# A change to a kernel

A Trainium2 kernel in raw Bass. Each change is traced through the code before it is run; then its result is given, and at the end why.

## The inputs

From the reference program:

~~~python
D_MODEL = 1024
BATCH = 1
SEQ = 256
DEPTH = 1
MOBA_HEADS = 8
HEAD_DIM = 64
MOBA_WIDTH = MOBA_HEADS * HEAD_DIM
MOBA_BLOCK = 256
MOBA_TOPK = 3
MOBA_Q_CHUNK = 32
ROPE_THETA = 500000.0
ROPE_DIM = HEAD_DIM // 4
RWKV_HEADS = 8
RWKV_WIDTH = RWKV_HEADS * HEAD_DIM
RWKV_DECAY_LORA = 64
RWKV_AAA_LORA = 64
RWKV_GATE_LORA = 128
RWKV_SHIFT_WIDTH = 3 * RWKV_WIDTH + RWKV_DECAY_LORA + RWKV_AAA_LORA + RWKV_GATE_LORA
GN_EPS = 64e-5
IN_SIZES = (MOBA_WIDTH, MOBA_WIDTH, MOBA_WIDTH, RWKV_SHIFT_WIDTH, 2 * D_MODEL)
IN_WIDTH = sum(IN_SIZES)
PEER_HEADS = 8
PEER_NKEYS = 128
PEER_EXPERTS = PEER_NKEYS * PEER_NKEYS
PEER_QDIM = 256
PEER_HALF = PEER_QDIM // 2
PEER_TOPK = 16
PEER_CHUNK = 128
RMS_EPS = 1e-6
NEG_INF = -1e30
NSA_HEADS = 8
NSA_KV_HEADS = 2
NSA_GROUP = NSA_HEADS // NSA_KV_HEADS
NSA_HEAD_DIM = 128
CMP_BLOCK = 32
CMP_STRIDE = 16
CMP_HIDDEN = 256
SEL_BLOCK = 64
SEL_TOPK = 16
WINDOW = 512
NSA_Q_BLOCK = 64
MLA_HEADS = 8
MLA_Q_RANK = 384
MLA_KV_RANK = 256
def setup_inputs(seed=0):
    out = dict(first_inputs(seed))
    for name, value in second_inputs(seed + 1).items():
        if name != "x":
            out[name + "_2"] = value
    return out
def setup_inputs(seed=0):
    import zlib
    import numpy as np
    out = dict(_drawn_inputs(seed))
    spreads = {}
    factors = {'b_ada': 3.548,
     'norm1_g': 5.045,
     'q_norm_g': 8.0,
     'k_norm_g': 8.0,
     'rwkv_w2': 6.459,
     'rwkv_k_k': 32.446,
     'rwkv_k_a': 4.026,
     'rwkv_ln_g': 22.42,
     'rwkv_ln_b': 58.282,
     'norm2_g': 3.846,
     'b_ada_2': 3.708,
     'attn_norm_2': 8.0,
     'ffn_norm_2': 14.9,
     'nsa_q_norm_2': 8.0,
     'nsa_kc_norm_2': 91.175,
     'nsa_ks_norm_2': 8.0,
     'nsa_kw_norm_2': 8.0,
     'cmp_k_pe_2': 5.174,
     'mla_cq_norm_2': 8.0,
     'mla_ckv_norm_2': 8.0,
     'mla_q_norm_2': 8.0,
     'mla_k_norm_2': 8.0,
     'b_conv_2': 33.562,
     'cmp_v_pe_2': 6.534}
    for name, (base, spread) in spreads.items():
        noise = np.random.default_rng([zlib.crc32(name.encode()), seed]).standard_normal(out[name].shape)
        drawn = base * np.exp(spread * noise) if base else spread * noise
        out[name] = __import__('jax').numpy.asarray(drawn.astype(out[name].dtype))
    for name, factor in factors.items():
        out[name] = (out[name] * factor).astype(out[name].dtype)
    return out
~~~

## The kernel

This version passes the check below. Parts that the changes do not touch are left out, as marked.

~~~python
from contextlib import ExitStack
import numpy as np
import concourse.bass as bass
from concourse import mybir
F32 = mybir.dt.float32
F32R = mybir.dt.float32r
I32 = mybir.dt.int32
U32 = mybir.dt.uint32
ALU = mybir.AluOpType
ACT = mybir.ActivationFunctionType
AX = mybir.AxisListType.X
P = 128
S = 256
D = 1024
KT = D // P
# ... lines 16 to 24 left out
NK = 128
# ... lines 26 to 28 left out
CB, CS = 32, 16
NCMP = S // CS - CB // CS + 1
MLH = 8
FT = 2816 // P
PHASES = [("w_in", 42), ("proj", 8), ("w_out", 8), ("wq", 16), ("peer", 2 * NK),
          ("w_in2", 43), ("uq", 6), ("uk", 4), ("uv", 4), ("cmp_k", 8), ("cmp_v", 8), ("cmp_w2", 1),
          ("w_o", 8), ("ffn", 3 * FT)]
FIRST = {}
_n = 0
for _name, _count in PHASES:
    FIRST[_name] = _n
    _n += _count
TILES = _n
COUNT = dict(PHASES)
WIDTH = {"cmp_w2": 512, "uq": 768, "uk": 512, "uv": 512}
RINGED = ["w_in", "proj", "w_out", "wq", "w_in2", "uq", "uk", "uv", "w_o"]
RING0 = {}
_n = 0
for _name in RINGED:
    RING0[_name] = _n
    _n += COUNT[_name]
SLOTS = 6
# ... lines 51 to 57 stand in the diff
AHALF = D // 2
COLS = [("norm1_g", 8), ("norm2_g", 8), ("attn_norm_2", 8), ("ffn_norm_2", 8),
        ("b_ada", 48), ("b_ada_2", 48), ("rwkv_mu", 14), ("rwkv_w0", 4), ("rwkv_a0", 4), ("rwkv_k_k", 4),
        ("rwkv_k_a", 4), ("rwkv_r_k", 4), ("rwkv_ln_g", 4), ("rwkv_ln_b", 4), ("q_norm_g", 1), ("k_norm_g", 1),
        ("nsa_q_norm_2", 1), ("nsa_ks_norm_2", 1), ("nsa_kw_norm_2", 1), ("nsa_kc_norm_2", 1),
# ... lines 63 to 88 left out
def shape_constants():
# ... lines 90 to 113 left out
    def table(width):
        half = width // 2
# ... lines 116 to 134 left out
def build_layer_pair(nc, a):
    with ExitStack() as ctx:
# ... lines 137 to 145 left out
        part = sb("part", [P, 4])
        mod2 = sb("mod2", [P, ADA * KT])
        with ExitStack() as plain:
            def plain_sb(name, shape):
                return plain.enter_context(nc.sbuf_tensor(name, shape, F32))
            wring = plain_sb("wring", [P, SLOTS, D])
# ... lines 152 to 164 left out
        def col(name, i=0, n=1):
            return cols[:, COL[name] + i:COL[name] + i + n]
# ... lines 167 to 176 left out
        zs = r0["zs"].rearrange("p (m t) -> p m t", m=14)
# ... lines 178 to 180 left out
        rA, _ = region(arena, 11776, [("qk", 2048), ("vtok", 1024), ("select1", NS1)])
# ... lines 182 to 184 left out
        qk = rA["qk"].rearrange("p (m t) -> p m t", m=8)
        vtok = rA["vtok"].rearrange("p (b f) -> p b f", b=TT)
        crow = rA["crow"]
        aring = rA["aring"].rearrange("p (s n) -> p s n", s=ASLOTS)
        zraw = arena[:, 7680:7680 + 14 * 257].rearrange("p (m t) -> p m t", m=14)
# ... lines 190 to 271 left out
        landed = [sem(f"landed{i}") for i in range(SLOTS)]
        tile_done = sem("tile_done")
        ring_free = sem("ring_free")
        alanded = [sem(f"alanded{i}") for i in range(ASLOTS)]
        ada_used = sem("ada_used")
# ... lines 277 to 281 left out
        half_landed, half_free, half_kept = sem("half_landed"), sem("half_free"), sem("half_kept")
        slot_of = lambda n: n % SLOTS
        count_at = lambda n: 16 * (n // SLOTS + 1)
        class Steps:
            def __init__(self, eng, s):
                self.eng, self.s, self.n = eng, s, 0
            def did(self, ins):
                ins.then_inc(self.s, 1)
                self.n += 1
                return self.n
            def settle(self):
                self.eng.wait_ge(self.s, self.n)
            def then(self, ins):
                self.did(ins)
                self.settle()
        def blocks(slot, k, width=128, at=0):
            return wring[:, slot, at + k * width:at + (k + 1) * width]
        def ring_tiles(pe, name, body):
            first, count, ring0 = FIRST[name], COUNT[name], RING0[name]
            def one(slot, bk, landing, ring_n):
                pe.wait_ge(landed[slot], landing)
                if ring_n is not None:
                    pe.wait_ge(ring_free, ring_n)
                body(slot, bank[bk]).then_inc(tile_done, 1)
# ... lines 306 to 321 left out
        def ring_tiles_split(pe, name, k0=None, k1=None):
# ... lines 323 to 325 left out
            def one(k, i=0):
                n = first + k
                pe.wait_ge(lo_ready, SLOTS * i + nth_split[n])
                pe.wait_ge(ring_free, SLOTS * i + (ring0 + k - BANKS + 1))
                split8(pe, bank[(ring0 + k) % BANKS][:, 0:S], n).then_inc(tile_done, 1)
# ... lines 331 to 341 left out
        def lo_phase(eng, name, k0=None, k1=None):
            k0 = SKIP.get(name, 0) if k0 is None else k0
            k1 = COUNT[name] if k1 is None else k1
            first, rounds = FIRST[name], (k1 - k0) // SLOTS
            with eng.Fori(0, rounds) as i:
                for n in range(first + k0, first + k0 + SLOTS):
                    tile_lo(eng, n, SLOTS * i + nth_split[n])
            for n in range(first + k0 + rounds * SLOTS, first + k1):
                tile_lo(eng, n, nth_split[n])
# ... lines 351 to 358 left out
        nth_split = {n: i + 1 for i, n in enumerate(split_tiles)}
        def act_hi(act, n, landing, used):
            act.wait_ge(landed[n % SLOTS], landing)
            if used is not None:
                act.wait_ge(tile_done, used)
            act.copy(whi[:, n % HSLOTS, :], wring[:, n % SLOTS, :]).then_inc(hi_ready, 1)
        def tile_lo(eng, n, upper):
            eng.wait_ge(hi_ready, upper)
            eng.tensor_tensor(wlo[:, n % SLOTS, :], wring[:, n % SLOTS, :], whi[:, n % HSLOTS, :].bitcast(F32),
                              ALU.subtract).then_inc(lo_ready, 1)
# ... lines 369 to 393 left out
        def tile_wait(eng, name, k):
            eng.wait_ge(tile_done, FIRST[name] + k + 1)
# ... lines 396 to 402 left out
        def norm_act(act, n, rt):
            act.wait_ge(ss_ready, n + 1)
            act.activation(rt, bank[3][:, 0:S], ACT.Sqrt, scale=1.0 / D, bias=col("eps")).then_inc(rt_ready, 1)
# ... lines 406 to 411 left out
        def norm_shift(dve, n, shift):
            for k in range(KT):
                dve.tensor_scalar(xn[:, k, :], xn[:, k, :], gsc[:, n, k:k + 1], modc(shift, k),
                                  ALU.mult, ALU.add).then_inc(xn_ready, 1)
# ... lines 416 to 419 left out
        def x_rest(eng, n):
            for k in range(0, KT, 2):
                eng.wait_ge(x_hi, KT * n + k + 2)
                eng.tensor_tensor(xlo[:, k:k + 2, :], xn[:, k:k + 2, :], xboth[:, k:k + 2, 0, :].bitcast(F32),
                                  ALU.subtract).then_inc(x_lo, 1)
# ... lines 425 to 438 left out
        def att_pe(pe, jobs):
# ... lines 440 to 448 left out
            def turn(j):
# ... lines 450 to 476 left out
        def att_act(act, jobs):
            def exps(j):
                n, buf = j["n"], j["buf"]
# ... lines 480 to 488 left out
            def copy(j):
                n, buf = j["n"], j["buf"]
# ... lines 491 to 500 left out
        def att_dve(dve, v, jobs):
            def maxima(j):
                n, buf, mask = j["n"], j["buf"], j["masks"][j["kind"]]
# ... lines 504 to 506 left out
                o, mx = (n % 2) * 384, buf["mx"][:, 4 * (n % 3):4 * (n % 3) + 4]
                for b, (at, w) in enumerate(spans(j)):
                    ins = dve.tensor_tensor_reduce(buf["sm"][:, o + at:o + at + w], bank[n % 2][:, at:at + w],
                                                   mask[:, at:at + w], j["scale"], -3e38,
                                                   ALU.add, ALU.max, mx[:, b:b + 1])
                v.then(ins)
                dve.tensor_scalar(mx[:, 2:4], mx[:, 0:2], -1.0, None, ALU.mult).then_inc(a_max, 1)
            def reciprocals(j):
# ... lines 515 to 518 left out
                s = j["buf"]["sm2"][:, 8 * (n % 3):8 * (n % 3) + 8]
                if j["gate"] is None:
                    dve.reciprocal(s[:, 4:6], s[:, 0:2]).then_inc(a_rec, 1)
                else:
                    v.then(dve.reciprocal(s[:, 2:4], s[:, 0:2]))
# ... lines 524 to 529 left out
        def att_pool(pool, jobs):
            for j in jobs:
                n, buf = j["n"], j["buf"]
                pool.wait_ge(a_rec, n + 1)
                o = (n % 3) * 384
# ... lines 535 to 541 stand in the diff
        qr = rM["qn"].rearrange("p (m t) -> p m t", m=8)
        moba_jobs = [dict(n=h, group=h, first=True, last=True, kind="causal", scale=MD ** -0.5, gate=None,
                          q=[qr[:, h // 2, :]], k=[kz[:, h, :]], M=128, buf=att1,
                          v=lambda b, h=h: vtok[:, b, (h // 2) * 128:(h // 2) * 128 + 128],
                          rows=(lo, hi)[h % 2], out=om[(lo, hi)[h % 2], h // 2, :], masks=dict(causal=c1["causal"]))
# ... lines 547 to 551 left out
        def sp_ada(sp):
            sp.dma_start(crow, a["crow"][0:1, :].to_broadcast([P, D])).then_inc(crow_loaded, 16)
            for t in range(2 * KT):
                if t == ASLOTS:
                    sp_loads(sp)
                if t >= ASLOTS:
# ... lines 558 to 583 stand in the diff
                sp.wait_ge(tile_done, freed)
                sp.dma_start(wring[:, slot, 0:w], a["w"][n][:, 0:w]).then_inc(landed[slot], 16)
            rounds = count // SLOTS if count >= 2 * SLOTS else 0
            if rounds:
                with sp.Fori(0, rounds) as i:
# ... lines 589 to 592 left out
        def sp_peer(sp):
            def tile(n, i=0):
                sp.wait_ge(tile_done, SLOTS * i + (n - SLOTS + 1))
                sp.dma_start(wring[:, n % SLOTS, :], a["w"][SLOTS * i + n]).then_inc(landed[n % SLOTS], 16)
            def half(u, i):
                sp.wait_ge(half_free, 3 * i + (u + 1))
                sp.dma_start(rG["half"], a["ada2"][3 * i + u]).then_inc(half_landed, 16)
            def back(j):
                if j < 3:
                    sp.wait_ge(h_stored[j % 3], 16 * ((EARLY - 1 - j % 3) // 3 + 1))
# ... lines 603 to 605 left out
            for n in range(P0, P0 + SLOTS):
                tile(n)
            for j in range(EARLY):
                sp.wait_ge(h_early, j + 1)
                sp.dma_start(spill[j], ge[:, j % 3, :]).then_inc(h_stored[j % 3], 16)
                tile(P0 + j + SLOTS)
            for j in range(3):
                back(j)
            for j in range(EARLY - 1):
# ... lines 615 to 631 stand in the diff
        def dve_ada(dve, n):
            dve.wait_ge(alanded[n % ASLOTS], 16 * (n // ASLOTS + 1))
            src = aring[:, n % ASLOTS, :]
            dve.tensor_tensor_reduce(src, src, crow, 1.0, 0.0, ALU.mult, ALU.add, mod[:, n:n + 1]).then_inc(ada_used, 1)
        def dve_add_bias(dve, v, lo_m, hi_m):
            v.then(dve.tensor_tensor(mod[:, lo_m:hi_m], mod[:, lo_m:hi_m],
                                     cols[:, COL["b_ada"] + lo_m:COL["b_ada"] + hi_m], ALU.add))
        def dve_gsc(dve, v, n):
            gain = ("norm1_g", "norm2_g", "attn_norm_2", "ffn_norm_2")[n]
            v.then(dve.scalar_tensor_tensor(gsc[:, n, :], modc(3 * n + 1, 0, KT), 1.0, col(gain, 0, KT),
                                            ALU.add, ALU.mult))
        def pe_w_in(pe):
            pe.wait_ge(xn_ready, KT)
            for t in range(4):
                pe.wait_ge(landed[t], 16)
                if t >= BANKS:
                    pe.wait_ge(ring_free, t - BANKS + 1)
                matmul8_tokens(pe, bank[t % BANKS], t).then_inc(tile_done, 1)
            pe.wait_ge(x_lo, 4)
            ring_tiles_split(pe, "w_in", 4, MB_SUMS_AT)
            pe_moba_sums(pe)
            ring_tiles_split(pe, "w_in", MB_SUMS_AT, MB_GIVE_AT)
            pe_moba_give(pe)
# ... lines 655 to 661 stand in the diff
                    act_hi_of(act, "w_in", t + 2)
                tile_wait(act, "w_in", t)
                bk = bank[t % BANKS]
                if t < 4:
                    ins = act.copy(vtok[:, :, t * 128:(t + 1) * 128], bk[:, 0:S].rearrange("p (b f) -> p b f", b=TT))
                elif t < 18:
                    ins = act.copy(zraw[:, t - 4, 1:257], bk[:, 0:S])
                elif t < 26:
                    ins = act.copy(qk[:, t - 18, :], bk[:, 0:S])
                else:
                    ins = act.activation(gates[:, t - 26, :], bk[:, 0:S], ACT.Sigmoid)
# ... lines 673 to 695 stand in the diff
            v.then(dve.tensor_scalar(ang, ang, col("rope_inv"), None, ALU.mult))
            v.then(dve.tensor_scalar(kf, ang, 1.0 / (2 * np.pi), 12582912.0, ALU.mult, ALU.add))
            v.then(dve.tensor_scalar(kf, kf, 12582912.0, None, ALU.subtract))
            rest = 2 * np.pi
            for bits in (6.28125, None, 0):
                if bits is None:
                    bits = float(np.float32(np.round(rest * 2 ** 20) / 2 ** 20))
                elif bits == 0:
                    bits = float(np.float32(rest))
                v.then(dve.scalar_tensor_tensor(ang, kf, -bits, ang, ALU.mult, ALU.add))
                rest -= bits
            v.then(dve.tensor_scalar(ang, ang, float(np.float32(3.1415925)), -float(np.float32(3.1415925)),
                                     ALU.min, ALU.max))
            v.then(dve.tensor_scalar(cs, ang, -1.0, None, ALU.mult))
            v.then(dve.tensor_tensor(cs, cs, ang, ALU.min))
            dve.tensor_scalar(cs, cs, float(np.pi / 2), None, ALU.add).then_inc(trig_arg, 1)
        def act_trig(act):
            act.wait_ge(trig_arg, 1)
            act.activation(rM["sin"], rM["ang"], ACT.Sin)
# ... lines 715 to 731 stand in the diff
            dve.wait_ge(mb_rot, 1)
            for g in range(4):
                ins = dve.tensor_tensor(msq.rearrange("p (m t) -> p m t", m=8)[:, 2 * g:2 * g + 2, :],
                                        bank[3 + g][:, :].rearrange("p (m t) -> p m t", m=2), over(rM["sin"], 2),
                                        ALU.mult)
            v.then(ins)
            dve.wait_ge(zk_clear, 1)
            dve.tensor_tensor(mqn[:, 0:1024], mt1[:, 0:1024], msq[:, 0:1024], ALU.add).then_inc(mb_q, 1)
            for h, r in enumerate((lo, hi)):
                dve.tensor_tensor(kz[r, h::2, :], mt1[r, 1024:2048].rearrange("p (m t) -> p m t", m=4),
# ... lines 742 to 748 stand in the diff
                    mm = pe.matmul(bank[3][32 * g:32 * g + 32, 0:S], c1["sum_pair"][:, 32 * r:32 * r + 32],
                                   msq[:, (2 * g + r) * S:(2 * g + r + 1) * S], start=(r == 0), stop=(r == 1))
            mm.then_inc(mb_ss, 1)
        def pe_moba_give(pe):
            pe.wait_ge(mb_inv, 1)
            for g in range(4):
                for r in range(2):
                    mm = pe.matmul(bank[3 + g][:, r * S:(r + 1) * S],
                                   c1["give_pair"][32 * g:32 * g + 32, 128 * r:128 * r + 128],
                                   mrt[32 * g:32 * g + 32, 0:S], start=True, stop=True)
# ... lines 759 to 764 left out
        def pe_moba(pe):
            pe.wait_ge(ring_free, COUNT["w_in"])
            pe.wait_ge(mb_q, 3)
            att_pe(pe, moba_jobs)
        def act_moba_roots(act):
            act.wait_ge(mb_ss, 1)
            act.activation(mrt[:, 0:S], bank[3][:, 0:S], ACT.Sqrt, scale=1.0 / MD, bias=col("eps")).then_inc(mb_rt, 1)
# ... lines 772 to 798 left out
        def act_rwkv(act):
# ... lines 800 to 802 left out
            act.activation(lora_in_t[:, 1, :], zs[:, 13, :], ACT.Sigmoid).then_inc(lora_in, 1)
# ... lines 804 to 832 left out
        def dve_rwkv(dve, v):
# ... lines 834 to 843 left out
            dve.tensor_tensor(cml, cum, lw, ALU.subtract).then_inc(rw_cum, 1)
# ... lines 845 to 860 left out
                dve.tensor_tensor(ARt[r, :, 1, c], sixteen(Pc)[r], sixteen(r0["zs"][:, 0:1024])[r], ALU.mult)
                dve.tensor_tensor(BD[r, 0, :, c], sixteen(kk)[r], sixteen(t1)[r], ALU.mult)
                dve.tensor_tensor(BD[r, 1, :, c], sixteen(r0["zs"][:, 1024:2048])[r], sixteen(rR["Pinv"])[r], ALU.mult)
                ins = dve.tensor_copy(BD[r, 2, :, c], sixteen(r0["zs"][:, 2048:3072])[r])
# ... lines 865 to 876 left out
            for q in range(4):
# ... lines 878 to 883 left out
                dve.tensor_tensor(TTm[:, s, :], TTm[:, s, :], over(ident, 4), ALU.add).then_inc(t_init, 1)
# ... lines 885 to 889 left out
            def update(n):
# ... lines 891 to 896 left out
                dve.tensor_tensor(TTm[:, s, :], TTm[:, s, :], quad(bank[6 + n % 2]), ALU.add).then_inc(t_new, 1)
# ... lines 898 to 1084 left out
        def dve_proj(dve, v):
            g2v = gates.rearrange("p (k m) t -> p k m t", k=2)
            for m in range(KT):
# ... lines 1088 to 1090 left out
                dve.tensor_tensor(mix1[:, m, :], mixt[:, m % 2, 0, :], mixt[:, m % 2, 1, :], ALU.add).then_inc(ring_free, 1)
        def pe_w_out(pe):
            pe.wait_ge(ring_free, RING0["w_out"])
            ring_tiles(pe, "w_out", lambda slot, bk: matmul8(pe, bk[:, 0:S], slot, mix1))
        def dve_residual(dve, name, vec):
            for m in range(KT):
# ... lines 1097 to 1099 left out
                ins.then_inc(ring_free, 1)
            dve.wait_ge(ring_free, RING0[name] + COUNT[name])
        sc_ready, sc_copied, pick_ready, t3_turned, t3_ready = (sem("sc_ready"), sem("sc_copied"), sem("pick_ready"),
                                                                sem("t3_turned"), sem("t3_ready"))
        gate_arg, gate_exp, iota_ready = sem("gate_arg"), sem("gate_exp"), sem("iota_ready")
# ... lines 1105 to 1111 left out
        def pe_route(pe):
            pe.wait_ge(x_lo, 8)
            ring_tiles_split(pe, "wq")
            pe.wait_ge(ring_free, RING0["wq"] + COUNT["wq"])
# ... lines 1116 to 1124 left out
        def act_route(act):
# ... lines 1126 to 1128 left out
            for t in range(COUNT["wq"]):
                act_hi_of(act, "wq", t + 2)
                tile_wait(act, "wq", t)
                act.copy(qp[:, t, :], ring_bank("wq", t)[:, 0:S]).then_inc(ring_free, 1)
            for n in range(NR // 4):
# ... lines 1134 to 1147 stand in the diff
        def pe_early(pe, j, k0=0, k1=KT):
            n = P0 + j
            if k0 == 0:
                pe.wait_ge(landed[n % SLOTS], count_at(n))
                if j >= 3:
# ... lines 1153 to 1155 left out
            if k1 == KT:
                mm.then_inc(tile_done, 1)
        def act_early(act, j):
            act.wait_ge(tile_done, P0 + j + 1)
            if j >= 3:
                act.wait_ge(h_stored[j % 3], 16 * (j // 3))
            act.activation(ge[:, j % 3, :], bank[j % 3][:, 0:S], ACT.Gelu).then_inc(h_early, 1)
# ... lines 1163 to 1167 left out
        def top16(dve, v, rows):
            for values, _, row, _ in rows:
                v.did(dve.max(values[:, 0:8], row))
            v.settle()
            for values, index, row, scratch in rows:
                v.did(dve.max_index(index[:, 0:8], values[:, 0:8], row))
                v.did(dve.match_replace(scratch, values[:, 0:8], row, -3e38))
            v.settle()
            for values, _, _, scratch in rows:
                v.did(dve.max(values[:, 8:16], scratch))
            v.settle()
            for values, index, _, scratch in rows:
                v.did(dve.max_index(index[:, 8:16], values[:, 8:16], scratch))
        def dve_route(dve, v):
# ... lines 1182 to 1196 left out
            dve.tensor_tensor(gate[:, :, :], best[:, :, :], best[:, :, 0:1].to_broadcast([P, NQ, PK]), ALU.subtract)\
               .then_inc(gate_arg, 1)
# ... lines 1199 to 1229 left out
        GROUPS = S // 4
        def dve_hot(dve):
            for n in range(GROUPS):
# ... lines 1233 to 1240 left out
        def early_beside(n):
            j, k = divmod(n, KT)
            return (TURN_AFTER + j, k) if TURN_AFTER + j < EARLY else None
        def pe_gates(pe):
            for n in range(GROUPS):
# ... lines 1246 to 1252 left out
                if early_beside(n):
                    j, k = early_beside(n)
                    pe_early(pe, j, k, k + 1)
        def act_gates(act):
            for n in range(GROUPS):
                act.wait_ge(g_ready, n + 1)
                act.copy(G[:, 4 * n:4 * n + 4, :], bank[3 + n % 4][:, :].rearrange("p (t j) -> p t j", t=4))\
                   .then_inc(g_copied, 1)
                if n and early_beside(n - 1) and early_beside(n - 1)[1] == KT - 1:
                    act_early(act, early_beside(n - 1)[0])
        P0 = FIRST["peer"]
# ... lines 1264 to 1270 stand in the diff
                mm = three(pe, accs[m], n, m, Whi[:, wb, :], Wlo[:, wb, :], first and m % 2 == 0, last,
                           skip_group_check=True)
            return mm
        tok_accs = [[bank[4 + 2 * b + f] for f in range(2)] for b in range(TT)]
# ... lines 1275 to 1285 left out
        def pe_peer(pe):
            def up(j, n, split, free):
# ... lines 1288 to 1290 left out
                wide8(pe, bank[j % 3][:, :], n).then_inc(tile_done, 1)
            def down(j, n, split, weighed, first=False, last=False):
                pe.wait_ge(lo_ready, split)
                pe.wait_ge(w_ready, weighed)
                down_tokens(pe, n, j % 3, first, last).then_inc(tile_done, 1)
            def turn(j, i=0, free=True):
                n, m = u_tile(j), v_tile(j - 1)
                up(j, n, 6 * i + nth_split[n], 3 * i + (j - EARLY - 2) if free else None)
                down(j - 1, m, 6 * i + nth_split[m], 3 * i + j)
            pe.wait_ge(g_copied, GROUPS)
            pe.wait_ge(h_early, EARLY)
            for j in range(EARLY - 1):
# ... lines 1303 to 1318 left out
        def act_peer(act):
# ... lines 1320 to 1322 left out
            def weigh(j, i=0):
                act.wait_ge(w_gated, 3 * i + (j + 1))
                if j >= 3:
                    act.wait_ge(tile_done, (6 * i if j >= EARLY else 0) + (v_tile(j - 3) + 1))
                act.copy(Whi[:, j % 3, :], ge[:, j % 3, :]).then_inc(w_hi, 1)
            def turn(j, i=0, free=True):
                n = u_tile(j)
                hi(n + 2, i)
                act.wait_ge(tile_done, 6 * i + (n + 1))
                act.wait_ge(w_ready, 3 * i + (j - 2))
                act.copy(ge[:, j % 3, :], bank[j % 3][:, S:2 * S]).then_inc(h_rest, 1)
                act.wait_ge(h_summed, 3 * i + (j - EARLY + 1))
# ... lines 1335 to 1341 left out
            act.activation(rG["crow2"], rG["crow2"], ACT.Silu).then_inc(half_free, 1)
            for j in range(EARLY):
                if j > 0:
                    hi(P0 + EARLY + j + 1)
                weigh(j)
            for j in range(EARLY, EARLY + 3):
                turn(j)
            with act.Fori(0, PEER_ROUNDS - 1) as i:
                for j in range(EARLY + 3, EARLY + 6):
                    turn(j, i)
            turn(NK - 1)
            act.wait_ge(tile_done, P0 + COUNT["peer"])
# ... lines 1354 to 1356 left out
        def dve_peer(dve, v):
            def lo(n, i=0):
                if n < P0 + COUNT["peer"]:
                    tile_lo(dve, n, 6 * i + nth_split[n])
            def lower(j, i=0):
                b = j % 3
                dve.wait_ge(w_hi, 3 * i + (j + 1))
                dve.tensor_tensor(Wlo[:, b, :], ge[:, b, :], Whi[:, b, :].bitcast(F32), ALU.subtract).then_inc(w_ready, 1)
            def turn(j, i=0):
                n, b = u_tile(j), j % 3
                lo(n + 2, i)
                dve.wait_ge(h_rest, 3 * i + (j - EARLY + 1))
                dve.tensor_tensor(ge[:, b, :], bank[j % 3][:, 0:S], ge[:, b, :], ALU.add).then_inc(h_summed, 1)
                dve.wait_ge(gelu_ready, 3 * i + (j - EARLY + 1))
                g = G[:, :, 3 * i + j] if j < NK - 1 else G[:, :, j]
                dve.tensor_tensor(ge[:, b, :], ge[:, b, :], g, ALU.mult).then_inc(w_gated, 1)
                lo(n + 3, i)
                lower(j, i)
            def half(u, i, second):
# ... lines 1376 to 1384 stand in the diff
                dve.tensor_tensor(ge[:, j % 3, :], ge[:, j % 3, :], G[:, :, j], ALU.mult).then_inc(w_gated, 1)
                if j == EARLY - 1:
# ... lines 1387 to 1398 stand in the diff
            dve_add_bias(dve, v, 6 * KT, 12 * KT)
            for n in (2, 3):
                dve_gsc(dve, v, n)
            dve.wait_ge(tile_done, FIRST["peer"] + COUNT["peer"])
# ... lines 1403 to 1405 left out
            for m in range(KT):
                if m % 2 == 0:
                    dve.wait_ge(tok_turned, m // 2 + 1)
                ins = dve.scalar_tensor_tensor(hT[:, m, :], bank[m // 2][:, (m % 2) * S:(m % 2 + 1) * S], modc(5, m),
                                               hT[:, m, :], ALU.mult, ALU.add)
# ... lines 1411 to 1413 left out
        def dve_add_accs(dve, vec):
            for m in range(KT):
                ins = dve.scalar_tensor_tensor(hT[:, m, :], accs[m], modc(vec, m), hT[:, m, :], ALU.mult, ALU.add)
# ... lines 1417 to 1421 left out
        def pe_w_in2(pe):
            pe.wait_ge(xn_ready, 3 * KT)
            first, ring0 = FIRST["w_in2"], RING0["w_in2"]
            for k in range(5):
                n, r = first + k, ring0 + k
                pe.wait_ge(landed[n % SLOTS], count_at(n))
                pe.wait_ge(ring_free, r - BANKS + 1)
                matmul8_tokens(pe, bank[r % BANKS], n % SLOTS).then_inc(tile_done, 1)
# ... lines 1430 to 1439 left out
        def act_w_in2(act):
            for k in range(43):
# ... lines 1442 to 1455 left out
                ins.then_inc(ring_free, 1)
# ... lines 1457 to 1470 left out
        def dve_nsa(dve, v):
            f = r2["F2"]
            dve.wait_ge(ring_free, RING0["w_in2"] + 27)
# ... lines 1474 to 1476 left out
            dve.reciprocal(r2["rs"][:, 0:S], r2["rs"][:, 0:S]).then_inc(n_inv, 1)
# ... lines 1478 to 1498 left out
            for i, pe_name in enumerate(("cmp_k_pe", "cmp_v_pe")):
                for g in range(NG):
                    src = F2[:, 12 + 2 * i + g, :]
                    for half in range(CB // CS):
                        part = src[:, half * CS:half * CS + NCMP * CS].rearrange("p (n l) -> p l n", l=CS)
# ... lines 1504 to 1506 left out
        def dve_compressed(dve, v):
            kt = r2["cmt"][0:NCMP, 0:256].rearrange("p (g f) -> p g f", g=NG)
            st8 = r2["kst"][0:NCMP, :]
            dve.wait_ge(tile_done, FIRST["cmp_w2"] + 1)
# ... lines 1511 to 1521 left out
            dve.tensor_scalar(r2["kcT"][:, 0:30], bank[7][:, 0:30], col("nsa_kc_norm_2"), None, ALU.mult).then_inc(cm_kc, 1)
            dve.wait_ge(ring_free, RING0["w_in2"] + 43)
# ... lines 1524 to 1558 left out
        def pe_compress(pe, i, name, t0, t1):
            if i == 0 and t0 == 0:
                pe.wait_ge(cm_x, 1)
                pe.wait_ge(ring_free, RING0["uv"] + COUNT["uv"])
            for t in range(t0, t1):
                n = FIRST[name] + t
                pe.wait_ge(landed[slot_of(n)], count_at(n))
# ... lines 1566 to 1569 left out
                mm.then_inc(tile_done, 1)
        def pe_compressed(pe):
            n = FIRST["cmp_w2"]
            pe.wait_ge(landed[slot_of(n)], count_at(n))
# ... lines 1574 to 1589 left out
            mm.then_inc(tile_done, 1)
# ... lines 1591 to 1595 left out
        def act_nsa_roots(act):
            act.wait_ge(n_ss, 1)
            act.activation(r2["rs"][:, 0:S], bank[3][:, 0:S], ACT.Sqrt, scale=1.0 / 128, bias=col("eps")).then_inc(n_rt, 1)
            act.wait_ge(c_ss, 1)
            for k, n in enumerate((3, 2)):
                act.activation(crs[:, k, :], bank[4 + k][:, 0:S], ACT.Sqrt, scale=1.0 / (n * 128),
                               bias=col("eps")).then_inc(c_rt, 1)
        def act_compressed(act):
            for i, name in enumerate(("cmp_k", "cmp_v")):
                act.wait_ge(tile_done, FIRST[name] + 8)
# ... lines 1606 to 1613 left out
            act.activation(r2["kst"][0:NCMP, 2:4], r2["kst"][0:NCMP, 0:2], ACT.Sqrt, scale=1.0 / 128,
                           bias=col("eps")[0:NCMP]).then_inc(cm_rt, 1)
# ... lines 1616 to 1627 left out
        def dve_mla(dve, v):
            v.then(dve.memset(kro[:, :, :], 0.0))
            dve.wait_ge(ring_free, RING0["uq"] + 6)
            dve.tensor_tensor(sq14[:, 0:12, :], qb[:, :, :], qb[:, :, :], ALU.mult).then_inc(l_sq, 1)
            dve.wait_ge(l_rt, 1)
            dve.reciprocal(r2["rs"][:, 0:S], r2["rs"][:, 0:S]).then_inc(l_inv, 1)
# ... lines 1634 to 1642 left out
            dve.tensor_scalar(krr, F2[:, 21, :], col("mla_k_rope"), None, ALU.mult).then_inc(l_q, 1)
# ... lines 1644 to 1654 left out
            dve.wait_ge(ring_free, RING0["uk"] + 4)
# ... lines 1656 to 1659 left out
            dve.reciprocal(r2["rs"][:, 0:S], r2["rs"][:, 0:S]).then_inc(l_inv, 1)
# ... lines 1661 to 1667 left out
            dve.wait_ge(ring_free, RING0["uv"] + 4)
# ... lines 1669 to 1672 left out
            dve.tensor_tensor(oA[:, :, :], oA[:, :, :], oB[:, :, :], ALU.add).then_inc(mix_ready, 1)
# ... lines 1674 to 1733 left out
        def act_mla(act):
            for t in range(6):
                tile_wait(act, "uq", t)
                act.copy(qb[:, 2 * t:2 * t + 2, :], ring_bank("uq", t)[:, :].rearrange("p (m t) -> p m t", m=2))\
                   .then_inc(ring_free, 1)
            for t in range(4):
                tile_wait(act, "uk", t)
                act.copy(kb[:, 2 * t:2 * t + 2, :], ring_bank("uk", t)[:, :].rearrange("p (m t) -> p m t", m=2))\
                   .then_inc(ring_free, 1)
            for t in range(4):
                tile_wait(act, "uv", t)
                act.copy(vb[:, :, 2 * t:2 * t + 2, :],
                         ring_bank("uv", t)[:, :].rearrange("p (b h f) -> p b h f", b=TT, h=2)).then_inc(ring_free, 1)
            for n in range(2):
# ... lines 1748 to 1750 left out
                act.activation(r2["rs"][:, 0:S], bank[3][:, 0:S], ACT.Sqrt, scale=1.0 / 192,
                               bias=col("eps")).then_inc(l_rt, 1)
# ... lines 1753 to 1764 left out
        def pe_ffn(pe):
            pe.wait_ge(x_lo, 16)
            def up(f, i):
                for k in range(2):
                    n = up_tile(f) + k
                    pe.wait_ge(lo_ready, 6 * i + nth_split[n])
                    if k == 0 and f >= 2:
                        pe.wait_ge(f_z, 2 * i + (f - 1))
                    split8(pe, bank[f % 2][:, k * S:(k + 1) * S], n).then_inc(tile_done, 1)
            def down(f, i, first=False, last=False):
                n = down_tile(f)
                pe.wait_ge(lo_ready, 6 * i + nth_split[n])
                pe.wait_ge(f_w, 2 * i + (f + 1))
                down8(pe, n, f % 2, first, last).then_inc(tile_done, 1)
# ... lines 1779 to 1786 left out
        def act_ffn(act):
            def z(f, i):
                act.wait_ge(tile_done, 6 * i + (up_tile(f) + 2))
# ... lines 1790 to 1800 left out
            def turn(f, i=0):
# ... lines 1802 to 1820 left out
        def dve_ffn(dve, v):
# ... lines 1822 to 1826 left out
            def one(f, i):
# ... lines 1828 to 1855 left out
                if f >= 2:
                    dve.wait_ge(tile_done, 6 * i + (down_tile(f - 2) + 1))
# ... lines 1858 to 1860 left out
                dve.tensor_tensor(Wlo[:, b, :], Wf[:, b, :], Whi[:, b, :].bitcast(F32), ALU.subtract).then_inc(f_w, 1)
# ... lines 1862 to 1870 left out
            dve.wait_ge(tile_done, TILES)
# ... lines 1872 to 1929 left out
        def _(dve):
            v = Steps(dve, vdone)
            dve.wait_ge(crow_ready, 1)
            for n in range(2 * KT):
                if n == ASLOTS:
                    dve.wait_ge(loaded, 64)
                    norm_squares(dve, sq0)
                if n == 2 * KT - 4:
                    norm_scale(dve, v, 0, rtn[0])
                dve_ada(dve, n)
            dve.wait_ge(ada_used, 2 * KT)
# ... lines 1941 to 1957 stand in the diff
            dve_residual(dve, "w_out", 2)
            norm_squares(dve, nsq[1])
            norm_scale(dve, v, 1, rtn[1])
            norm_shift(dve, 1, 3)
            x_rest(dve, 1)
            lo_phase(dve, "wq")
# ... lines 1964 to 1969 left out
            x_rest(dve, 2)
            lo_phase(dve, "w_in2", SKIP["w_in2"], 27)
# ... lines 1972 to 1975 left out
            norm_scale(dve, v, 3, rtn[3])
            norm_shift(dve, 3, 9)
            x_rest(dve, 3)
            dve_ffn(dve, v)
# ... lines 1980 to 1986 stand in the diff
            pool.wait_ge(lo_ready, nth_split[FIRST["w_in2"] + 26])
            lo_phase(pool, "w_in2", 27)
            att_pool(pool, nsa_jobs + mla_jobs)
def column_tiles(w):
    k, n = w.shape
    return w.reshape(k // 128, 128, n // 128, 128).transpose(2, 1, 0, 3).reshape(n // 128, 128, k)
def pack_weights(x):
    w = np.zeros((TILES, 128, D), np.float32)
    def put(name, tiles, at=0):
        first = FIRST[name] + at
        w[first:first + len(tiles), :, :tiles.shape[2]] = tiles
    w_in = x["w_in"][0]
    put("w_in", column_tiles(np.concatenate([w_in[:, 1024:1536], w_in[:, 1536:3328], w_in[:, 0:1024], w_in[:, 3328:]], 1)))
# ... lines 2000 to 2002 left out
    u = x["peer_u"][0].reshape(NK, NK, KT, 128).transpose(1, 3, 2, 0).reshape(NK, 128, D)
    v = x["peer_v"][0].reshape(NK, NK, D).transpose(1, 0, 2)
    p0 = FIRST["peer"]
    e = EARLY
    w[p0:p0 + e] = u[:e]
    w[p0 + e:p0 + 2 * e - 1] = v[:e - 1]
    w[p0 + 2 * e - 1:p0 + 2 * NK - 1:2] = u[e:]
    w[p0 + 2 * e:p0 + 2 * NK - 1:2] = v[e - 1:-1]
    w[p0 + 2 * NK - 1] = v[-1]
# ... lines 2012 to 2034 left out
def pack_columns(x):
# ... lines 2036 to 2040 left out
    part = {n: turned(x[n]) for n, k in COLS if n in x and x[n].size == 128 * k}
# ... lines 2042 to 2051 left out
def lay_out(x):
    x = {k: np.asarray(v) for k, v in x.items()}
    keep, const1, const2 = shape_constants()
    ada = np.ascontiguousarray(x["w_ada"][0].T.reshape(6 * KT, 128, D))
# ... lines 2056 to 2078 left out
~~~

## The check

Each version is built for the chip and then run in the instruction-level simulator with its race detector on. The run must end, and the outputs must be finite and agree with the reference within bounds. A version can fail by a data race, a semaphore race, a deadlock, NaN or inf, wrong values, a read of memory that it has not written, or a refusal by the build. The simulator fills memory that was never written with NaN and refuses most reads of bytes that still belong to an earlier tile.

## Change 1, to the kernel above

~~~diff
--- before.py
+++ after.py
@@ -51,7 +51,7 @@
 BANKS = 3
 HSLOTS = 3
 SPLIT = ["w_in", "wq", "peer", "w_in2", "ffn"]
-EARLY = 31
+EARLY = 34
 SKIP = {"w_in": 4, "w_in2": 5, "peer": EARLY}
 ADA = 12
 ASLOTS = 4
@@ -535,7 +535,7 @@
                 for b, (at, w) in enumerate(spans(j)):
                     p = buf["pe"][:, o + at:o + at + w]
                     f = 8 * (n % 3) + 4 + b
-                    ins = pool.tensor_scalar(p, p, buf["sm2"][:, f:f + 1], None, ALU.mult)
+                    ins = pool.tensor_scalar(p, p, buf["sm2"][:, f:f + 1], 1.0, ALU.mult, ALU.mult)
                 ins.then_inc(a_prob, 1)
         all_rows, lo, hi = slice(0, 128), slice(0, 64), slice(64, 128)
         kz = rM["kz"].rearrange("p (h t) -> p h t", h=MH)
@@ -558,26 +558,29 @@
                     sp.wait_ge(ada_used, t - ASLOTS + 1)
                 sp.dma_start(aring[:, t % ASLOTS, :], a["ada"][t]).then_inc(alanded[t % ASLOTS], 16)
         def sp_w_in(sp):
-            def tile(t, i=0):
-                sp.wait_ge(tile_done, 12 * i + (t - SLOTS + 1))
-                sp.dma_start(wring[:, t % SLOTS, :], a["w"][12 * i + t]).then_inc(landed[t % SLOTS], 16)
-            def ada(n, i=0):
-                sp.wait_ge(ada_used, 12 * i + (n - ASLOTS + 1))
-                sp.dma_start(aring[:, n % ASLOTS, :], a["ada"][12 * i + n]).then_inc(alanded[n % ASLOTS], 16)
-            rest = 6 * KT - 2 * KT
+            def tile(t):
+                sp.wait_ge(tile_done, t - SLOTS + 1)
+                sp.dma_start(wring[:, t % SLOTS, :], a["w"][t]).then_inc(landed[t % SLOTS], 16)
+            def ada(n):
+                sp.wait_ge(ada_used, n - ASLOTS + 1)
+                sp.dma_start(aring[:, n % ASLOTS, :], a["ada"][n]).then_inc(alanded[n % ASLOTS], 16)
             for t in range(SLOTS):
                 sp.dma_start(wring[:, t, :], a["w"][t]).then_inc(landed[t], 16)
             sp.dma_start(r0["const1"], a["const1"][:, 0:NC1]).then_inc(c1_loaded, 16)
             sp.dma_start(rA["select1"], a["const1"][:, NC1:NC1 + NS1]).then_inc(c1_loaded, 16)
-            turn = 12
-            with sp.Fori(0, rest // turn) as i:
-                for u in range(turn):
-                    tile(SLOTS + u, i)
-                    ada(2 * KT + u, i)
-            for k in range(rest // turn * turn, COUNT["w_in"] - SLOTS):
-                tile(SLOTS + k)
-                if k < rest:
-                    ada(2 * KT + k)
+            for k in range(4, ADA_AHEAD + 4):
+                for n in ada_at(k):
+                    ada(n)
+            for k in range(4, 42):
+                if k + 2 < COUNT["w_in"]:
+                    tile(k + 2)
+                for n in ada_at(k + ADA_AHEAD):
+                    ada(n)
+        Z_TURNS = range(7, 21)
+        ADA_TURNS = [k for k in range(4, 42) if not (k in Z_TURNS[2:] and k % 2)]
+        ADA_AHEAD = 3
+        def ada_at(k):
+            return [2 * KT + ADA_TURNS.index(k)] if k in ADA_TURNS else []
         def sp_weights(sp, name, skip=0):
             first, count, w = FIRST[name] + skip, COUNT[name] - skip, WIDTH.get(name, D)
             def one(slot, n, freed):
@@ -615,17 +618,19 @@
                 if j + 3 < EARLY:
                     back(j + 3)
                 tile(v_tile(j) + SLOTS)
-            first, end = u_tile(EARLY), PEER_ROUNDS - 1
-            half(0, 0)
+                if j + 2 in LONE_HALVES:
+                    half(LONE_HALVES.index(j + 2), 0)
+            first, end, lone = u_tile(EARLY), PEER_ROUNDS - 1, len(LONE_HALVES)
+            half(lone, 0)
             with sp.Fori(0, end) as i:
                 for u in range(SLOTS):
                     tile(first + SLOTS + u, i)
                     if u % 2:
-                        half(u // 2 + 1, i)
+                        half(lone + u // 2 + 1, i)
             for n in range(first + SLOTS * (end + 1), P0 + 2 * NK):
                 tile(n)
                 if n >= P0 + 2 * NK - 2:
-                    half(3 * end + n - (P0 + 2 * NK - 2) + 1, 0)
+                    half(lone + 3 * end + n - (P0 + 2 * NK - 2) + 1, 0)
         def act_head(act):
             act.wait_ge(crow_loaded, 16)
             act.activation(crow, crow, ACT.Silu).then_inc(crow_ready, 1)
@@ -655,7 +660,7 @@
             ring_tiles_split(pe, "w_in", MB_GIVE_AT, MB_ROT_AT)
             pe_moba_turn(pe)
             ring_tiles_split(pe, "w_in", MB_ROT_AT, 42)
-        MB_SUMS_AT, MB_GIVE_AT, MB_ROT_AT = 31, 37, 40
+        MB_SUMS_AT, MB_GIVE_AT, MB_ROT_AT = 33, 37, 41
         def act_w_in(act):
             for t in range(42):
                 if t + 2 >= SKIP["w_in"]:
@@ -673,23 +678,19 @@
                 ins.then_inc(ring_free, 1)
                 if t == MB_SUMS_AT - 1:
                     act_moba_roots(act)
-        def pool_w_in(pool):
-            x_rest(pool, 0)
-            lo_phase(pool, "w_in")
         mb_sq, mb_ss, mb_rt, mb_qn, mb_rot, mb_q = (sem("mb_sq"), sem("mb_ss"), sem("mb_rt"), sem("mb_qn"),
                                                     sem("mb_rot"), sem("mb_q"))
         mb_inv, mb_given = sem("mb_inv"), sem("mb_given")
         trig_arg, trig = sem("trig_arg"), sem("trig")
         zk_clear = sem("zk_clear")
         msq, mrt, mqn, mt1 = rM["sq"], rM["rt"], rM["qn"], rM["t1"]
-        def dve_shift(dve, v):
-            dve.wait_ge(ring_free, 18)
-            v.then(dve.memset(zraw[:, :, 0:1], 0.0))
-            v.then(dve.tensor_tensor(zs[:, :, :], zraw[:, :, 0:S], zraw[:, :, 1:S + 1], ALU.subtract))
-            for m in range(14):
-                ins = dve.scalar_tensor_tensor(zs[:, m, :], zs[:, m, :], col("rwkv_mu", m), zraw[:, m, 1:S + 1],
-                                               ALU.mult, ALU.add)
-            v.then(ins)
+        def dve_shift_start(dve, v):
+            v.did(dve.memset(zraw[:, :, 0:1], 0.0))
+        def dve_shift(dve, v, m):
+            dve.wait_ge(ring_free, 4 + m + 1)
+            v.then(dve.tensor_tensor(zs[:, m, :], zraw[:, m, 0:S], zraw[:, m, 1:S + 1], ALU.subtract))
+            v.did(dve.scalar_tensor_tensor(zs[:, m, :], zs[:, m, :], col("rwkv_mu", m), zraw[:, m, 1:S + 1],
+                                           ALU.mult, ALU.add))
         def dve_trig(dve, v):
             ang, kf, sn, cs = rM["ang"], rM["kf"], rM["sin"], rM["cos"]
             v.then(dve.tensor_copy(ang, posi))
@@ -715,17 +716,40 @@
             act.activation(rM["cos"], rM["cos"], ACT.Sin).then_inc(trig, 1)
         def pool_moba(pool):
             pool.memset(rM["kz"], 0.0).then_inc(zk_clear, 1)
-        SHIFT_AT, MOBA_AT = 34, 42
-        def dve_moba_start(dve, v):
-            dve.wait_ge(ring_free, 26)
-            dve.tensor_tensor(msq, rA["qk"], rA["qk"], ALU.mult).then_inc(mb_sq, 1)
-            dve_trig(dve, v)
-        def dve_moba(dve, v):
+        def dve_w_in(dve, v):
+            x_rest(dve, 0)
+            dve_shift_start(dve, v)
+            v.settle()
+            for k in range(4, 42):
+                n = FIRST["w_in"] + k
+                tile_lo(dve, n, nth_split[n])
+                if k in Z_TURNS:
+                    dve_shift(dve, v, k - 7)
+                for n in ada_at(k):
+                    dve_ada(dve, n)
+                if k in (29, 30):
+                    h = k - 29
+                    dve.wait_ge(ring_free, 22 + 4 * h)
+                    dve.tensor_tensor(msq[:, 1024 * h:1024 * h + 1024], rA["qk"][:, 1024 * h:1024 * h + 1024],
+                                      rA["qk"][:, 1024 * h:1024 * h + 1024], ALU.mult).then_inc(mb_sq, 1)
+                if k == 32:
+                    dve_trig(dve, v)
+                if k == 36:
+                    dve.wait_ge(mb_rt, 1)
+                    dve.reciprocal(mrt[:, 0:S], mrt[:, 0:S]).then_inc(mb_inv, 1)
+                if k == 39:
+                    dve_moba_given(dve)
+            v.settle()
+            dve.wait_ge(ada_used, 6 * KT)
+            dve_add_bias(dve, v, 2 * KT, 6 * KT)
+            dve_gsc(dve, v, 1)
+        def dve_moba_given(dve):
             for g in range(4):
                 dve.wait_ge(mb_given, g + 1)
                 dve.scalar_tensor_tensor(mqn[:, 512 * g:512 * g + 512], rA["qk"][:, 512 * g:512 * g + 512],
                                          col(("q_norm_g", "k_norm_g")[g // 2]), bank[3 + g][:, :],
                                          ALU.mult, ALU.mult).then_inc(mb_qn, 1)
+        def dve_moba(dve, v):
             dve.wait_ge(mb_qn, 4)
             dve.wait_ge(trig, 1)
             v.then(dve.tensor_tensor(mt1.rearrange("p (m t) -> p m t", m=8), qr[:, :, :], over(rM["cos"], 8), ALU.mult))
@@ -742,7 +766,7 @@
                                   msq[r, 1024:2048].rearrange("p (m t) -> p m t", m=4), ALU.add).then_inc(mb_q, 1)
             att_dve(dve, v, moba_jobs)
         def pe_moba_sums(pe):
-            pe.wait_ge(mb_sq, 1)
+            pe.wait_ge(mb_sq, 2)
             pe.wait_ge(c1_loaded, 32)
             for r in range(2):
                 for g in range(4):
@@ -1134,14 +1158,13 @@
                 act.wait_ge(sc_ready, n + 1)
                 act.copy(sc[:, 4 * n:4 * n + 4, :], bank[3 + n % 4][:, :].rearrange("p (r n) -> p r n", r=4))\
                    .then_inc(sc_copied, 1)
-            act.wait_ge(gate_arg, 1)
             for j in range(0, EXP_AFTER):
                 act_early(act, j)
             act.wait_ge(gate_arg, 1)
             act.activation(rK["gate"], rK["gate"], ACT.Exp).then_inc(gate_exp, 1)
             for j in range(EXP_AFTER, TURN_AFTER):
                 act_early(act, j)
-        EXP_AFTER, TURN_AFTER = 21, 25
+        EXP_AFTER, TURN_AFTER = 19, 26
         h_early = sem("h_early")
         h_stored = [sem(f"h_stored{i}") for i in range(3)]
         h_back = [sem(f"h_back{i}") for i in range(3)]
@@ -1264,7 +1287,8 @@
         u_tile = lambda j: P0 + (j if j < EARLY else 2 * j - 1)
         v_tile = lambda j: P0 + (EARLY + j if j < EARLY - 1 else 2 * j + 2 if j < NK - 1 else 2 * NK - 1)
         PEER_ROUNDS = (NK - 1 - EARLY) // 3
-        assert 3 * PEER_ROUNDS == NK - 1 - EARLY == 2 * 6 * KT
+        LONE_HALVES = (12, 18, 24)
+        assert 3 * PEER_ROUNDS == NK - 1 - EARLY == 2 * 6 * KT - len(LONE_HALVES)
         accs = [bank[4 + m // 2][:, (m % 2) * S:(m % 2 + 1) * S] for m in range(KT)]
         def down8(pe, n, wb, first, last):
             for m in range(KT):
@@ -1376,9 +1400,9 @@
                 dve.wait_ge(half_landed, 48 * i + 16 * (u + 1))
                 c = rG["crow2"][:, AHALF:] if second else rG["crow2"][:, :AHALF]
                 dve.tensor_tensor_reduce(rG["half"], rG["half"], c, 1.0, 0.0, ALU.mult, ALU.add,
-                                         part[:, u:u + 1]).then_inc(half_free, 1)
+                                         part[:, u % 3:u % 3 + 1]).then_inc(half_free, 1)
                 dve.wait_ge(half_free, 3 * i + (u + 2))
-                dve.tensor_copy(mod2[:, bass.ds(3 * i + u, 1)], part[:, u:u + 1]).then_inc(half_kept, 1)
+                dve.tensor_copy(mod2[:, bass.ds(3 * i + u, 1)], part[:, u % 3:u % 3 + 1]).then_inc(half_kept, 1)
             dve.wait_ge(g_copied, GROUPS)
             for j in range(EARLY):
                 dve.wait_ge(h_back[j % 3], 16 * (j // 3 + 1))
@@ -1387,12 +1411,15 @@
                     lo(u_tile(EARLY))
                 lo(v_tile(j))
                 lower(j)
-            halves = 2 * 6 * KT
-            for start, end in ((0, PEER_ROUNDS // 2), (PEER_ROUNDS // 2, PEER_ROUNDS)):
+                if j in LONE_HALVES:
+                    half(LONE_HALVES.index(j), 0, False)
+            halves, lone = 2 * 6 * KT, len(LONE_HALVES)
+            switch = (6 * KT - lone) // 3
+            for start, end in ((0, switch), (switch, PEER_ROUNDS)):
                 with dve.Fori(start, end) as i:
                     for j in range(EARLY, EARLY + 3):
                         turn(j, i)
-                        half(j - EARLY, i, start > 0)
+                        half(lone + j - EARLY, i, start > 0)
             turn(NK - 1)
             dve.wait_ge(half_kept, halves)
             v.then(dve.tensor_tensor(mod[:, 6 * KT:], mod2[:, 0:6 * KT], mod2[:, 6 * KT:], ALU.add))
@@ -1941,17 +1968,7 @@
             dve_add_bias(dve, v, 0, 2 * KT)
             dve_gsc(dve, v, 0)
             norm_shift(dve, 0, 0)
-            for n in range(2 * KT, 6 * KT):
-                if n == SHIFT_AT:
-                    dve_shift(dve, v)
-                if n == MOBA_AT:
-                    dve_moba_start(dve, v)
-                dve_ada(dve, n)
-            dve.wait_ge(mb_rt, 1)
-            dve.reciprocal(mrt[:, 0:S], mrt[:, 0:S]).then_inc(mb_inv, 1)
-            dve.wait_ge(ada_used, 6 * KT)
-            dve_add_bias(dve, v, 2 * KT, 6 * KT)
-            dve_gsc(dve, v, 1)
+            dve_w_in(dve, v)
             dve_moba(dve, v)
             dve_rwkv(dve, v)
             dve_proj(dve, v)
@@ -1980,7 +1997,6 @@
         @block.gpsimd
         def _(pool):
             pool_moba(pool)
-            pool_w_in(pool)
             att_pool(pool, moba_jobs)
             pool_rwkv(pool)
             pool_route(pool)
~~~

### Trace

1. Hunks in order.
- Constants: `EARLY` 31→34.
- `att_pool`: second scalar `1.0, ALU.mult`.
- `sp_w_in`: unrolled, with `ada_at`, `ADA_TURNS`, `ADA_AHEAD`; touches wring, aring, `landed`, `alanded`.
- `sp_peer`: lone halves through `half_free`/`half_landed`.
- `MB_*_AT`: 33/37/41.
- `pool_w_in` removed; `dve_shift` per m; `dve_w_in` new; `mb_sq` counts 2.
- `act_route`: one `gate_arg` wait gone; `EXP_AFTER, TURN_AFTER = 19, 26`.
- `LONE_HALVES`, `part` index `u % 3`, `switch`.
- The DVE body calls the new `dve_w_in`; the Pool body no longer calls `pool_w_in`.

2. Peer counts with EARLY=34. NK-1-EARLY = 93, PEER_ROUNDS = 31, and 2·6·8−3 = 93, so the assert holds. u_tile(34) = P0+67; v tiles 0..32 are P0+34..P0+66; they abut. SP loads P0..P0+5, then P0+6..P0+39, then v_tile(j)+6 = P0+40..P0+72; the Fori begins at P0+73, and its tail P0+253..255 closes the set. `back` for j=0 waits 16·((33)//3+1) = 192; there are 12 stores with j%3=0. It agrees.

3. Halves. SP issues half 0, 1, 2 at j = 10, 16, 22, then half 3, then 4+3i..6+3i for i<30 (last 93), then 94 and 95: 96 in all. DVE consumes 0, 1, 2 at j = 12, 18, 24, then 3+3i+0..2. Its wait `3 * i + (u + 2)` for u=3, i=0 is 5: one Silu plus four reduces. `switch` = 45/3 = 15 puts the change of crow half at index 3+45 = 48. `part[:, u % 3]` stays within [P, 4]. Does SP at j=10 block DVE at 12? SP needs `tile_done` for down(10), which needs lower(10), earlier on DVE. No cycle.

4. `ADA_TURNS`: 38 turns less odd 9..19 (6) is 32, equal to 48−16. SP issues `ada` for turns 4, 5, 6 first, then turn k+3 at iteration k; its wait names `dve_ada(n-4)`, at a turn no later than k−1. DVE turn k−1 needs `hi_ready` for tile k−1, landed at SP iteration k−3. Tiles 6..41 are issued at k=4..39. Closed.

5. `dve_shift` at turn k has m=k−7 and waits `ring_free` ≥ k−2. ACT gives hi(k) in its trip t=k−2, after copying tile k−3, so ring_free is already k−2. Column 0 is memset and settled beforehand. The subtract is settled by `v.then` before the in-place multiply-add. RAW holds; the Trainium skill warns that consecutive DVE instructions alone would not give that.

6. `msq` halves at k=29 and 30 wait for 22 and 26, matching qk tiles 18..21 and 22..25; `pe_moba_sums` waits for 2. Roots follow ACT's t=32; the reciprocal at k=36 waits `mb_rt`; the give follows PE tile 36; `dve_moba_given` at k=39 waits `mb_given`. The give needs only `mb_inv` and tiles up to 36, whose lo parts were issued earlier. No cycle. `mqn` is now written while `crow` and `aring` are still read at k=40, 41. Do rM's qn and rA's ring overlap? The rM layout is left out; this remains open.

7. `lo_ready` and `x_lo`: DVE now makes every increment up to the Pool's w_in2 part, which waits `lo_ready` at tile 26 first. One producer at a time. The Pool's `1.0, ALU.mult` is an ordinary second scalar on SBUF data.

8. `act_route` runs earlies 0..18 before `gate_arg`. Does `ge` share bytes with route scratch? The layout of `ge` is left out, so nothing is claimed.

9. Early tiles beside the gates. GROUPS = 256//4 = 64, KT = 8. `early_beside(n)` returns (26 + n//8, n%8) while 26 + n//8 < 34, so n//8 = 0..7: all 64 groups carry an early piece. On PE, n=0 gives (26,0), n=7 gives (26,7), n=32 gives (30,0), n=63 gives (33,7). So the matmuls of j=33 finish in the last trip.

10. ACT: `if n and early_beside(n - 1) and early_beside(n - 1)[1] == KT - 1`, with n in range(64). It fires for n−1 = 7, 15, 23, 31, 39, 47, 55, that is n = 8..56, giving j = 26..32. Early 33 ends at n−1 = 63, which needs n = 64, and `range(GROUPS)` stops at 63. Is there a call after the loop? The printed function ends with `act_early(act, early_beside(n - 1)[0])`, and the next line is `P0 = FIRST["peer"]`; by the line numbers nothing is hidden between them.

11. Is that trailing trip lost before the change as well? With TURN_AFTER=25 and EARLY=31, j = 25..30 takes 48 groups; j=30 ends at n=47 and fires at n=48. All 31 were covered, so no drain was needed then. An unseen unconditional drain of EARLY−1 would have doubled early 30 there. `act_route` supplies `range(0, 19)` and `range(19, 26)`: 26 calls. The total is 26 + 7 = 33.

12. Consequence. `h_early` is incremented only in `act_early`, among the printed lines, and reaches 33. PE: `pe.wait_ge(h_early, EARLY)` needs 34 in `pe_peer`. SP: `sp.wait_ge(h_early, j + 1)` for j=33 needs 34, so spill 33 is never stored, `back(0)` waits for `h_stored[0]` ≥ 192 with only 11 stores done, and `h_back` stays short. DVE then waits on `h_back[0]` at j=0, and ACT's `weigh(0)` waits on `w_gated`. No one can raise `h_early`, as ACT has left `act_gates`. Lines 1320–1322 and 1335–1341 of `act_peer` and the ACT block body are left out; a conditional drain there would be the only escape, and it would have been idle code before.

13. Weighing. The missing `act_early(33)` strands PE and SP on every schedule. The possible overlaps in steps 6 and 8 rest on unseen layouts and are only possible. The other counts agree. The forecast is a hang at the start of the peer phase, with `h_early` stuck at 33 against a wait for 34.

Verdict before the run: it deadlocks (chance of passing: 12 in 100).

### Result

The version deadlocked.

~~~text
DeadlockException: Deadlock detected!
simulate(): machine quiescent with 18 timeline(s) still parked — deadlock:
  core 0 I-10736: parked on SemWait { wait: SyncWait { sync_type: semaphore, id: 130, ant_name: Some("lo_ready"), wait_mode: sem_ge_imm, wait_value: Some(298), wait_reg: None }, receive_overhead_ns: 8 }
  core 0 I-3479: parked on SemWait { wait: SyncWait { sync_type: semaphore, id: 206, ant_name: Some("h_early"), wait_mode: sem_ge_imm, wait_value: Some(34), wait_reg: None }, receive_overhead_ns: 12 }
  core 0 I-481: parked on SemWait { wait: SyncWait { sync_type: semaphore, id: 206, ant_name: Some("h_early"), wait_mode: sem_ge_imm, wait_value: Some(34), wait_reg: None }, receive_overhead_ns: 0 }
  core 0 I-6836: parked on SemWait { wait: SyncWait { sync_type: semaphore, id: 201, ant_name: Some("w_gated"), wait_mode: sem_ge_imm, wait_value: Some(1), wait_reg: None }, receive_overhead_ns: 8 }
  core 0 I-9329: parked on SemWait { wait: SyncWait { sync_type: semaphore, id: 210, ant_name: Some("h_back0"), wait_mode: sem_ge_imm, wait_value: Some(16), wait_reg: None }, receive_overhead_ns: 7 }
[cut]
~~~

## Trying a fix

Steps 10 to 12 found it: two waits want `h_early` at 34, `h_back0` 16 and `w_gated` 1 hang behind them, and `lo_ready` 298 is the Pool's later `w_in2` wait; the printed list is cut. A repair supplies `act_early` for tile 33 after the loop, where its last matmul piece is issued.

~~~diff
--- before.py
+++ after.py
@@ -1284,4 +1284,6 @@
                 if n and early_beside(n - 1) and early_beside(n - 1)[1] == KT - 1:
                     act_early(act, early_beside(n - 1)[0])
+            if early_beside(GROUPS - 1):
+                act_early(act, EARLY - 1)
         P0 = FIRST["peer"]
         u_tile = lambda j: P0 + (j if j < EARLY else 2 * j - 1)
~~~

The call waits for `tile_done` at `P0 + 34` and for 11 stores of `ge` slot 0, all reachable from `h_early` 31, then raises `h_early` to 34. That frees PE and SP, and `h_stored[0]` reaches 192. The peer phase now runs for the first time with lone halves; their counts close by step 3. An overlap of `rG`'s half buffer with an unseen region, or a fault in a left-out line, remains the main risk. Chance of passing: 84 in 100.

The patched version passed the check.

The run confirms that one more `act_early` call completes the peer phase in the simulator; the patched version was not run on a chip. It cures the fault, adds no order beyond what the waits need, and keeps all of change 1. `TURN_AFTER` = 27 would likely also do, if PE's left-out calls follow it. Reading `lo_ready` 298 as the Pool's wait rests partly on the left-out `split_tiles`, so it is likely.

## Why change 1 failed

The rule is that a wait which no increment can meet never ends; it comes from the code. A chip would hang too (not run): the Trainium skill's page on debugging hangs lists unsatisfiable semaphore waits. Before the change, spare trips protected these lines: early pieces filled 48 of the 64 groups, so a consumer one trip behind PE still had a trip for the last tile.

The trace in hindsight. The forecast was right. Steps 9 to 11 decided it.

One false detail, in step 12: "`back(0)` waits for `h_stored[0]` ≥ 192". SP never reaches `back(0)`; its own wait for `h_early` ≥ 34 stands ahead of it in the same queue.

Step 12 also allowed for a drain in left-out lines; the result shows there was none. Steps 6 and 8 left overlaps open because layouts are left out. The patched version keeps that code and passed, which settles them for the simulator only.

To carry over. When a loop handles the previous trip's work, and a change to constants makes that work fill the last trip, count the consumer's increments against the wait and look for a step after the loop.
